# A change to a kernel

A Trainium2 kernel in raw Bass. Each change is traced through the code before it is run; then its result is given, and at the end why.

## The inputs

From the reference program:

~~~python
D_MODEL = 1024
BATCH = 1
SEQ = 512
DEPTH = 2
CHUNK = 64
Q_BLOCK = 128
EPS = 1e-6
NEG_INF = -1e30
MLA_HEADS = 8
QK_NOPE = 64
QK_ROPE = 32
V_HEAD = 64
Q_LORA = 256
KV_LORA = 128
ROPE_THETA = 10000.0
MLA_WIDTH = MLA_HEADS * V_HEAD
POOL_WINDOWS = (2, 4, 8, 16)
POOL_GROUPS = 4
POOL_GROUP_DIM = 64
POOL_WIDTH = POOL_GROUPS * POOL_GROUP_DIM
POOL_MAX_WIN = 16
SGU_BLOCK = 128
SGU_GROUPS = 4
SGU_GROUP_DIM = 64
SGU_WIDTH = SGU_GROUPS * SGU_GROUP_DIM
CONV_K = 3
CONV_WIDTH = 256
N_BRANCH = 4
D_FF = ((8 * D_MODEL + 3 * 256 - 1) // (3 * 256)) * 256
IN_SIZES = (Q_LORA, KV_LORA, QK_ROPE, POOL_WIDTH, SGU_WIDTH, SGU_WIDTH,
            CONV_WIDTH, CONV_WIDTH, CONV_WIDTH, N_BRANCH * D_MODEL)
IN_WIDTH = sum(IN_SIZES)
DEPTH_2 = 1
GRID_W = 64
CTX_LEN = 256
NA_HEADS = 8
NA_HEAD_DIM = 64
NA_WIN_ROWS = 8
NA_WIN_COLS = 16
GLA_HEADS = 4
GLA_DK = 64
GLA_DV = 128
GLA_GATE_RANK = 16
GLA_GATE_TAU = 16.0
GLA_LOG_ALPHA_MIN = -1.0
GLA_CHUNK = 64
N_MOD = 6
def setup_inputs(seed=0):
    out = dict(first_inputs(seed))
    for name, value in second_inputs(seed + 1).items():
        if name != "x":
            out[name + "_2"] = value
    return out
def setup_inputs(seed=0):
    import zlib
    import numpy as np
    out = dict(_drawn_inputs(seed))
    spreads = {}
    factors = {'g_cq': 7.263,
     'g_ckv': 4.575,
     'ctx_2': 5.787,
     'c_ctx_2': 3.493,
     'b_mod_2': 6.276,
     'norm1_g_2': 8.0,
     'norm2_g_2': 8.0,
     'na_q_norm_g_2': 8.0,
     'na_k_norm_g_2': 8.0,
     'na_rpb_2': 8.0,
     'gla_w_alpha_2': 6.223,
     'gla_b_alpha_2': 4.224,
     'gla_norm_g_2': 8.0,
     'w_branch_na_2': 2.981}
    for name, (base, spread) in spreads.items():
        noise = np.random.default_rng([zlib.crc32(name.encode()), seed]).standard_normal(out[name].shape)
        drawn = base * np.exp(spread * noise) if base else spread * noise
        out[name] = __import__('jax').numpy.asarray(drawn.astype(out[name].dtype))
    for name, factor in factors.items():
        out[name] = (out[name] * factor).astype(out[name].dtype)
    return out
~~~

## The kernel

This version passes the check below. Parts that the changes do not touch are left out, as marked.

~~~python
import numpy as np
import concourse.bass as bass
from concourse import mybir
from contextlib import ExitStack
F32 = mybir.dt.float32
F32R = mybir.dt.float32r
ALU = mybir.AluOpType
ACT = mybir.ActivationFunctionType
AXX = mybir.AxisListType.X
P, S, D, KT, TT = 128, 512, 1024, 8, 4
DEPTH, HEADS, FT, CTX = 2, 8, 22, 256
EPS = 1e-6
SCALE_MLA = (64 + 32) ** -0.5
BL = 140
B_CQ, B_KR, B_PIN, B_SU, B_SV, B_CVC, B_CVX, B_CVB = 0, (3, 5), (4, 6), 7, 9, 11, 13, 16
B_UQN, B_UQR, B_UKV, B_HEAD, B_BRA, B_OUT, B_FFN, B_DOWN = 15, 18, 19, 20, 52, 64, 72, 116
# ... lines 17 to 19 left out
        ("bra", (4, 4, 4, 4, 0, 0, 0, 0)), ("out", (2, 2, 2, 2, 0, 0, 0, 0)), ("ffn", (11, 11, 11, 11, 0, 0, 0, 0)),
        ("down", (2, 2, 2, 2, 0, 0, 0, 0))]
FIRST_USE, _t = {}, [0] * 8
for _name, _n in USES:
# ... lines 24 to 29 stand in the diff
B2 = DEPTH * BL
N_EARLY = 25
B2_NA, B2_BRA, B2_OUT, B2_FFN = B2 + N_EARLY, B2 + N_EARLY + 12, B2 + N_EARLY + 24, B2 + N_EARLY + 32
EARLY_2 = [(n, None) for n in ("lr_c", "kgc0", "zc0", "zc1")]
# ... lines 34 to 75 left out
G_PRE_MIX, G_CQ, G_CKV, POOL_SCALE, G_SGU, CONV_W, G_POST_MIX, G_PRE_FFN, G_POST_FFN = 0, 8, 10, 11, 13, 15, 21, 29, 37
W_POOL, W_SGU, B_SGU, N_PARAM = 45, 45 + 256, 45 + 256 + 512, 45 + 256 + 512 + 256
C_IDENT, C_ONES, C_ROPE, C_INV, C_WIN, C_EPS, C_MASKQ, C_MASKK, N_CONST = 0, 128, 256, 768, 800, 802, 803, 931, 1059
class Count:
    def __init__(self, sem):
        self.sem, self.base, self.n, self.outer = sem, 0, 0, []
# ... lines 82 to 93 left out
def build(nc, io):
    NB = io["weights"].shape[0]
    ctx = ExitStack()
    with ctx:
        top = [((nc.sbuf_base + 63) // 64) * 64]
        def at(name, shape, offset, dt=F32):
            return nc.alloc_sbuf_tensor_at(name, shape, dt, offset=offset)
# ... lines 101 to 106 left out
        resid = keep("resid", [P, KT, S])
        act_hi_at, act_lo_at = top[0], top[0] + KT * S * 4
        act_hi, act_lo = keep("act_hi", [P, KT, S], F32R), keep("act_lo", [P, KT, S], F32R)
        w_raw = keep("w_raw", [P, 2, 1024])
        w_hi, w_lo = keep("w_hi", [P, 2, 1024], F32R), keep("w_lo", [P, 2, 1024], F32R)
        tmp = keep("tmp", [P, 4, S])
# ... lines 113 to 144 left out
        mix, mix_end = region(phase)
# ... lines 146 to 150 left out
        early, _ = region(mix_end[0])
# ... lines 152 to 157 left out
        s_u, s_v = early("s_u", [P, 2, S]), early("s_v", [P, TT, 256])
        cv_b = early("cv_b", [P, 2, S])
        cv_z = early("cv_z", [P, 2, 2 + S])
# ... lines 161 to 166 stand in the diff
        v_st = late("v_st", [P, TT, 2, 64])
        q_st = at("q_st", [100, 2, S], (nc.sbuf_usable_end - 4096) // 64 * 64)
        oa_hi, oa_lo = at("oa_hi", [P, 4, S], phase, F32R), at("oa_lo", [P, 4, S], phase + 8192, F32R)
        merge, _ = region(mrg_at)
        mrg_hi, mrg_lo = at("mrg_hi", [P, KT, S], phase + 16384, F32R), merge("mrg_lo", [P, KT, S], F32R)
        raw_hi, raw_lo = at("raw_hi", [P, KT, S], phase, F32R), at("raw_lo", [P, KT, S], phase + KT * S * 4, F32R)
        rows, rows_pos = region(phase)
        f_hi = at("f_hi", [P, FT, S], rows_pos[0], F32R)
        f_lo = at("f_lo", [P, FT, S], rows_pos[0] + FT * S * 4, F32R)
        y = at("y", [P, KT, S], act_hi_at)
        mod_acc = at("mod_acc", [P, 32, P], act_lo_at)
# ... lines 178 to 181 left out
        squares = [spread[:, 4 * j:4 * j + 4, :].rearrange("p j c -> p (j c)") for j in range(2)]
        sum_sq = tmp[:, 2, :]
        rstd_row, root_row = squares
# ... lines 185 to 223 left out
        ident, ones = const[:, C_IDENT:C_IDENT + P], const[:, C_ONES:C_ONES + P]
# ... lines 225 to 230 left out
        def col(start, j):
            return params[:, start + j:start + j + 1]
        bank = [ctx.enter_context(nc.psum_tensor(f"bank{i}", [P, 512], F32)) for i in range(8)]
        def sem(name):
            return ctx.enter_context(nc.semaphore(name))
        const_loaded, params_loaded = sem("const_loaded"), sem("params_loaded")
        x_loaded = [sem(f"x_loaded{k}") for k in range(KT)]
        raw_loaded = [sem("raw_loaded0"), sem("raw_loaded1")]
        hi_split, blocks_split, blocks_done = sem("hi_split"), sem("blocks_split"), sem("blocks_done")
        bank_free = [sem(f"bank_free{b}") for b in range(8)]
        x_ready = sem("x_ready")
        y_sq, y_sum, root_done, spread_done, bc_done = (sem(n) for n in (
            "y_sq", "y_sum", "root_done", "spread_done", "bc_done"))
        x_sq, x_summed, x_root = sem("x_sq"), sem("x_summed"), sem("x_root")
        t_ready, hi_ready, lo_ready = sem("t_ready"), sem("hi_ready"), sem("lo_ready")
# ... lines 246 to 276 left out
            sem(n) for n in ("k_rope_2", "q_rope_2", "k_root", "k_spread", "q_root", "o_root", "o_spread", "att_ready",
                             "y_t", "y_hi_ready", "y_lo_ready"))
        bias_loaded = [sem(f"bias_loaded{j}") for j in range(4)]
        na_scored, na_negmax, na_prob_ready, na_normed, na_turned, na_prob_t_ready, na_pv, na_o_hi = (
# ... lines 281 to 286 stand in the diff
                eng.wait_ge(blocks_done, BLOCK_OF[name])
            else:
                eng.wait_ge(part_done, PART_OF[name])
        def read_out(eng, name):
# ... lines 291 to 297 left out
        def _(sp):
            weights = io["weights"]
            mods = io["mods"]
            def load(b, j):
                sp.wait_ge(blocks_split, b + 1)
                sp.dma_start(w_raw[:, j, :], weights[b]).then_inc(raw_loaded[j], 16)
            for k in range(KT):
                sp.dma_start(resid[:, k, :], io["x"][k]).then_inc(x_loaded[k], 16)
# ... lines 306 to 316 left out
            with sp.Fori(B2 // 2, NB // 2) as i:
                for j in range(2):
                    load(2 * i + j, j)
            for b in range(NB // 2 * 2, NB):
                load(b, b % 2)
        @block.gpsimd
        def _(pool):
            def split(b, j):
                nc.gpsimd.tensor_tensor(w_hi[:, j, :], w_raw[:, j, :], one[:, 0:1].to_broadcast([P, 1024]), ALU.mult)\
                    .then_inc(hi_split, 1)
                pool.wait_ge(hi_split, b + 1)
                nc.gpsimd.tensor_tensor(w_lo[:, j, :], w_raw[:, j, :], w_hi[:, j, :].bitcast(F32),
                                        ALU.subtract).then_inc(blocks_split, 1)
            nc.gpsimd.memset(one[:, 0:1], 1.0).then_inc(blocks_split, 1)
            nc.gpsimd.memset(one[:, 1:2], 1.0).then_inc(blocks_split, 1)
            pool.wait_ge(blocks_split, 2)
# ... lines 333 to 343 stand in the diff
                split(b, b % 2)
        @block.tensor
        def _(pe):
            mm = nc.tensor.matmul
# ... lines 348 to 358 left out
            def free(b, n):
                pe.wait_ge(bank_free[b], n + 1)
# ... lines 361 to 366 left out
            def y_norm_last(n):
                pe.wait_ge(y_sq, 8 * n + 8)
                for tt in range(TT):
                    last = mm(bank[7][:, 0:4], squares[1][:, tt * P:tt * P + P], pick[:, 3 - tt:7 - tt], start=False,
                              stop=(tt == TT - 1))
                last.then_inc(y_sum, 1)
            def keep_warm(n):
                for _ in range(n):
                    mm(bank[5][:, :], ones, rope, start=True, stop=True)
            def y_norm_spread(n):
                pe.wait_ge(spread_done, n + 1)
                mm(bank[6][:, :], ones, squares[0], start=True, stop=True).then_inc(bc_done, 1)
# ... lines 379 to 384 stand in the diff
                    if between is not None:
                        between(k)
            def high_parts(out, slot, tile, rows_hi, rows_lo, start):
                mm(out, w_hi[:, slot, tile * P:tile * P + P], rows_hi, start=start, stop=False)
# ... lines 389 to 391 left out
            def block_product(b, out, slot, rows_hi, rows_lo, ks, start=True, stop=True, norm=None, each=None):
                pe.wait_ge(hi_split, b + 1)
                for t, k in enumerate(ks):
                    high_parts(out, slot, t, rows_hi[:, k, :], rows_lo[:, k, :], start and t == 0)
                    if each is not None:
                        each(k)
                if norm is not None:
                    y_norm_first(norm)
                take(b)
# ... lines 401 to 406 stand in the diff
                pe.wait_ge(hi_split, b + 1)
                for k in range(KT):
                    pe.wait_ge(raw_hi_ready, k + 1)
                    mm(out, w_hi[:, slot, k * P:k * P + P], raw_hi[:, k, :], start=(k == 0), stop=False)
# ... lines 411 to 417 left out
            def half_full(b, out, slot, half):
                if half == 0:
                    pe.wait_ge(hi_split, b + 1)
                    for k in range(KT):
                        mm(out, w_hi[:, slot, k * P:k * P + P], act_hi[:, k, :], start=(k == 0), stop=False)
                    for k in range(4):
                        mm(out, w_hi[:, slot, k * P:k * P + P], act_lo[:, k, :], start=False, stop=False)
                else:
                    for k in range(4, KT):
                        mm(out, w_hi[:, slot, k * P:k * P + P], act_lo[:, k, :], start=False, stop=False)
                    take(b)
# ... lines 429 to 435 stand in the diff
                for k in range(KT):
                    pe.wait_ge(lo_ready, lo0 + k + 1)
# ... lines 438 to 445 stand in the diff
            def shift_sums(j, slot):
                pe.wait_ge(shift_ready, 2)
                for w in (w_hi, w_lo):
                    for k in range(KT):
                        last = mm(bank[4][:, j * 2:j * 2 + 2], w[:, slot, k * P:k * P + P], shift_parts[:, k, :],
                                  start=(w is w_hi and k == 0), stop=(w is w_lo and k == KT - 1))
                return last
            def first_from_raw(b0, odd):
                for j in range(4):
                    b, slot, ks = b0 + j, (j + odd) % 2, range(KT - 1 if j == 0 else KT)
# ... lines 456 to 467 left out
                    if j == 0:
                        x_norm_sum(2 * DEPTH + 1, KT - 1)
# ... lines 470 to 472 left out
            def ffn(b0, lo0, ordinal, down_ordinal, f0, odd=0, norm=None, post_norm=None, ahead=None,
                    within=None, from_raw=False):
                def pairs(i, js):
                    for j in js:
                        free(j, ordinal(j) + i)
                        full(b0 + 4 * i + j, bank[j][:, :], (j + odd) % 2)
                for j in range(2):
                    free(j, ordinal(j))
                if from_raw:
                    for j in (2, 3):
# ... lines 483 to 490 stand in the diff
                    pe.wait_ge(hi_split, b + 1)
                    for k in range(KT):
                        pe.wait_ge(lo_ready, lo0 + k + 1)
                        high_parts(bank[0][:, :], odd % 2, k, act_hi[:, k, :], act_lo[:, k, :], k == 0)
                    take(b)
                    for k in range(KT):
                        last = low_part(bank[0][:, :], odd % 2, k, act_hi[:, k, :], k == KT - 1)
                    last.then_inc(blocks_done, 1)
                    pairs(1, (1, 2, 3))
                with pe.Fori(2 if from_raw else 1, FT // 2) as i:
                    pairs(i, range(4))
                for i in range(2):
                    for m in range(4):
                        if ahead is not None:
                            ahead(4 * i + m)
                        free(m, down_ordinal(m) + i)
                        for part in range(3):
                            pe.wait_ge(f_lo_ready, f0 + 2 + (16 if part < 2 else FT))
                            block_product(b0 + 2 * FT + 12 * i + 3 * m + part, bank[m][:, :], (3 * m + part + odd) % 2,
# ... lines 510 to 512 left out
            def merging(l, b_bra, which, at, odd=0):
                at_hi, at_lo, _, _, _, _, heads_from = at
                with pe.Fori(0, 2) as i:
                    for pr in range(2):
                        b0 = b_bra + 6 * i + 3 * pr
# ... lines 518 to 528 left out
            def w_out(l, b_out, which, at, odd=0, norm=None, then=None):
                _, _, _, _, m_hi, m_lo, _ = at
                for m in range(KT):
# ... lines 532 to 538 left out
                    else:
                        block_product(b_out + m, bank[m % 4][:, :], (m + odd) % 2, m_hi, m_lo, range(KT),
                                      norm=norm if m == KT - 1 else None)
# ... lines 542 to 573 left out
            for k in range(KT):
                if k in SQUARED_BY_ACT:
                    pe.wait_ge(x_sq, SQUARED_BY_ACT.index(k) + 1)
                else:
                    pe.wait_ge(x_sq_odd, k // 2 + 1)
                mm(bank[7][:, :], ones, tmp[:, k % 4, :], start=(k == 0), stop=(k == KT - 1)).then_inc(x_summed, 1)
# ... lines 580 to 583 left out
            for l in range(DEPTH):
# ... lines 585 to 592 left out
                for u, b in ((4, B_PIN[0]), (5, B_PIN[1]), (6, B_SU), (7, B_SU + 1)):
                    if u < 6:
                        k_r(u - 4)
                    if u == 5:
                        out = early_bank(u)
                        pe.wait_ge(hi_split, BL * l + b + 1)
                        for k in range(KT):
                            pe.wait_ge(lo_ready, 16 * l + k + 1)
# ... lines 601 to 686 left out
                with pe.Fori(0, HEADS // 2) as i:
                    for s in range(2):
                        h = 8 * l + 2 * i + s
                        b0 = BL * l + B_HEAD + 8 * i + 4 * s
# ... lines 691 to 738 left out
                ffn(BL * l + B_FFN, 16 * l + 8, lambda b: use("ffn", b, 0, l), lambda b: use("down", b, 0, l), FT * l,
                    norm=2 * l + 1, post_norm=2 * l + 1, ahead=context_sums if l == DEPTH - 1 else None,
                    within=first_mods if l == DEPTH - 1 else None)
                if l < DEPTH - 1:
# ... lines 743 to 748 left out
                    outs = [bank[0][:, :], bank[1][:, :]]
# ... lines 750 to 904 left out
            def in_tiles(p):
                pe.wait_ge(qk_ready, 2 * p + 2)
                for d in range(2):
                    c = 2 * d + p
                    decayed = (cum if d == 0 else la)
                    outs = [take_bank(f"att{2 * p + s}_{d}") for s in range(2)]
# ... lines 911 to 918 left out
            def outputs(p, between=None):
# ... lines 920 to 923 left out
                outs = [take_bank(f"o{2 * p + s}") for s in range(2)]
# ... lines 925 to 989 left out
            def na_scores(n):
# ... lines 991 to 994 left out
                ends = k_na[:, p, 0:S].rearrange("p (a t) -> p a t", t=64)[:, 0:8:7, :]
# ... lines 996 to 1120 left out
        def _(act):
# ... lines 1122 to 1181 left out
            def merging(l, b_bra, which, at):
                at_hi, _, gates, _, m_hi, _, _ = at
                with act.Fori(0, 2) as i:
                    for pr in range(2):
                        b0 = b_bra + 6 * i + 3 * pr
# ... lines 1187 to 1190 left out
                        for j in range(2):
                            m = 4 * i + 2 * pr + j
                            act.wait_ge(mrg_ready, 8 * l + m + 1)
                            run(m_hi[:, m, :], bank[2 + j][:, :], ACT.Copy).then_inc(mrg_hi_ready, 1)
# ... lines 1195 to 1201 left out
            def raw_high(l, k):
                run(raw_hi[:, k, :], resid[:, k, :], ACT.Copy, scale=g_pre[:, k:k + 1]).then_inc(raw_hi_ready, 1)
            act.wait_ge(g_pre_loaded, 16)
            for k in range(KT):
                act.wait_ge(x_ready, k + 1)
                if k in SQUARED_BY_ACT:
                    if k >= 4:
                        act.wait_ge(x_summed, k - 4 + 1 + 2)
                    run(tmp[:, k % 4, :], resid[:, k, :], ACT.Square).then_inc(x_sq, 1)
                if k < 4:
                    raw_high(0, k)
                elif k > 4:
                    run(bank[k - 3][:, :], resid[:, k - 1, :], ACT.Copy, scale=g_pre[:, k - 1:k]).then_inc(x_in_bank, 1)
                    act.wait_ge(x_in_bank, k - 4)
                    run(raw_hi[:, k - 1, :], bank[k - 3][:, :], ACT.Copy).then_inc(raw_hi_ready, 1)
            run(bank[5][:, :], resid[:, KT - 1, :], ACT.Copy, scale=g_pre[:, KT - 1:KT]).then_inc(x_in_bank, 1)
            act.wait_ge(x_in_bank, 4)
            run(raw_hi[:, KT - 1, :], bank[5][:, :], ACT.Copy).then_inc(raw_hi_ready, 1)
# ... lines 1220 to 1222 left out
            for l in range(DEPTH):
                x_norm(2 * l)
                act.wait_ge(x_ready, 16 * l + 8)
                act.dma_start(params[:, :], io["params"][l]).then_inc(params_loaded, 16)
                act.wait_ge(x_rstd, l + 1)
                run(bank[6][:, :], rstd_row, ACT.Copy).then_inc(x_bc, 1)
                apply_hi(l)
                for u in range(3):
                    act.wait_ge(bank_free[u], use("early", u, 0, l) + 2)
                    run(tmp[:, u, :], cq_raw[:, u, :], ACT.Square).then_inc(cq_sq, 1)
                for u in (5,):
                    act.wait_ge(blocks_done, BL * l + B_PIN[u - 4] + 1)
                    run(pin[:, u - 4, 16:], bank[EARLY_BANK[u]][:, :], ACT.Copy).then_inc(bank_free[EARLY_BANK[u]], 1)
                act.wait_ge(cq_ss, l + 1)
                run(root_c[:, 0:4], bank[7][:, 0:4], ACT.Sqrt, bias=eps, scale=1.0 / 256)
                run(root_c[:, 4:8], bank[7][:, 4:8], ACT.Sqrt, bias=eps, scale=1.0 / 128).then_inc(cq_root, 1)
                for u in (6, 7):
                    act.wait_ge(blocks_done, BL * l + B_SU + u - 5)
                    run(s_u[:, u - 6, :], bank[EARLY_BANK[u]][:, :], ACT.Copy).then_inc(bank_free[EARLY_BANK[u]], 1)
                act.wait_ge(blocks_done, BL * l + B_SV + 2)
                for tt in range(TT):
                    run(cv_b[:, tt // 2, tt % 2 * 256:tt % 2 * 256 + 256], bank[tt][:, 0:256], ACT.Square, accum_out=ss_v[:, tt:tt + 1])
                    run(s_v[:, tt, :], bank[tt][:, 0:256], ACT.Copy).then_inc(bank_free[tt], 1)
                for u in range(8, 12):
                    evacuated(u, l)
                run(root_v[:, :], ss_v[:, :], ACT.Sqrt, bias=eps, scale=1.0 / 256).then_inc(sv_root, 1)
                for j in range(3):
                    act.wait_ge(cqn_t, 3 * l + j + 1)
                    run(br_hi[:, j, :], cq_raw[:, j, :], ACT.Copy).then_inc(cqn_hi, 1)
                for u in (12, 13):
                    act.wait_ge(blocks_done, BL * l + B_CVC + u - 11)
                    run(cv_c[:, u % 2, :], bank[EARLY_BANK[u]][:, :], ACT.Copy).then_inc(bank_free[EARLY_BANK[u]], 1)
                act.wait_ge(blocks_done, BL * l + B_UQN + 1)
                for m in range(4):
                    u = 16 + m
                    run(q_nope[:, m, :], bank[EARLY_BANK[u]][:, :], ACT.Copy).then_inc(bank_free[EARLY_BANK[u]], 1)
                for u in (20, 21):
                    act.wait_ge(blocks_done, BL * l + B_CVB + u - 19)
                    run(cv_b[:, u % 2, :], bank[EARLY_BANK[u]][:, :], ACT.Copy).then_inc(bank_free[EARLY_BANK[u]], 1)
                for j in range(2):
                    act.wait_ge(conv_ready, 2 * l + j + 1)
                    run(br_hi[:, 4 + j, :], bank[6 + j][:, :], ACT.Copy).then_inc(br_hi_ready, 1)
                for m in range(4):
                    u = K_NOPE_USE[m]
                    act.wait_ge(k_nope_done, 4 * l + m + 1)
                    run(k_nope[:, m, :], bank[EARLY_BANK[u]][:, :], ACT.Copy).then_inc(bank_free[EARLY_BANK[u]], 1)
# ... lines 1269 to 1277 left out
                for c in range(2):
                    act.wait_ge(sgu_ready, 2 * l + c + 1)
                    run(br_hi[:, 2 + c, :], bank[EARLY_BANK[36 + c]][:, :], ACT.Copy).then_inc(br_hi_ready, 1)
                with act.Fori(0, HEADS // 2) as i:
                    for s in range(2):
                        h = 8 * l + 2 * i + s
                        b0 = BL * l + B_HEAD + 8 * i + 4 * s
                        def sigmoid(j):
                            act.wait_ge(blocks_done, b0 + j + 1)
# ... lines 1287 to 1292 left out
                        for qt in range(TT):
                            keys, at_p = (qt + 1) * P, qt * (qt + 1) // 2 * P
                            act.wait_ge(negmax_ready, 4 * h + qt + 1)
                            run(prob[:, at_p:at_p + keys], bank[4 + qt][:, 0:keys], ACT.Exp,
                                bias=negmax[:, qt:qt + 1], scale=SCALE_MLA,
# ... lines 1298 to 1301 left out
                        for kt, at_t in ((1, 512), (2, 896)):
                            act.wait_ge(prob_turned, 4 * h + kt + 1)
                            run(prob_t[:, s, at_t:at_t + (TT - kt) * P], bank[4 + kt][:, 0:(TT - kt) * P],
                                ACT.Copy).then_inc(prob_t_ready, 1)
                    act.wait_ge(pv_done, 4 * l + i + 1)
                    run(oa_hi[:, i, :], bank[3][:, :], ACT.Copy).then_inc(oa_hi_ready, 1)
                merging(l, BL * l + B_BRA, use, merge_1)
# ... lines 1309 to 1317 stand in the diff
                    act.dma_start(second[:, :], io["second"]).then_inc(second_loaded, 16)
                ffn_scaled(BL * l + B_FFN, lambda b: use("ffn", b, 0, l), FT * l)
                act.dma_start(g_pre[:, :], io["g_pre"][l + 1]).then_inc(g_pre_loaded, 16)
                rows_out(2 * l + 1, BL * l + B_DOWN, 3, context_norm if l == DEPTH - 1 else None)
                if l < DEPTH - 1:
                    act.wait_ge(g_pre_loaded, 16 * (l + 1) + 16)
                    for k in range(KT):
                        act.wait_ge(x_ready, 16 * l + 16 + k + 1)
                        raw_high(l + 1, k)
                        act.wait_ge(x_summed, 8 * (2 * l + 2) + k + 1)
                        run(squares[k % 2], resid[:, k, :], ACT.Square).then_inc(x_sq, 1)
                else:
                    def context_out(k):
# ... lines 1331 to 1336 left out
                        act.wait_ge(x_ready, 16 * l + 16 + k + 1)
# ... lines 1338 to 1344 left out
            def apply_hi_mod(n, shift, src=lambda k: tmp[:, k % 4, :]):
                for k in range(KT):
                    act.wait_ge(t_ready, 8 * (DEPTH + n) + k + 1)
                    run(act_hi[:, k, :], src(k), ACT.Identity, bias=mod(shift, k)).then_inc(hi_ready, 1)
# ... lines 1349 to 1362 left out
            run(la[:, :, :], la[:, :, :], ACT.Ln, bias=ones[:, 0:1]).then_inc(ln_ready, 1)
# ... lines 1364 to 1367 left out
            for m in range(4):
# ... lines 1369 to 1375 left out
                run(grid(k_na[:, m, 0:S]), raster, ACT.Copy, scale=sec(S_NAK)).then_inc(bank_free[BANK_OF[f"kn{m}"]], 1)
# ... lines 1377 to 1380 left out
            def values_turned(m):
                ready(act, f"vtc{m}")
                run(v_na[:, 0:4, m * P:m * P + P], bank[BANK_OF[f"vt{m}"]][:, :].rearrange("p (t d) -> p t d", t=4),
                    ACT.Copy).then_inc(bank_free[BANK_OF[f"vt{m}"]], 1)
                run(v_na[:, 4:6, m * P:m * P + P],
                    bank[BANK_OF[f"vtc{m}"]][:, 0:CTX].rearrange("p (t d) -> p t d", t=2),
                    ACT.Copy).then_inc(bank_free[BANK_OF[f"vtc{m}"]], 1)
            for m in range(4):
# ... lines 1389 to 1391 left out
                run(grid(v_feat[:, m % 2, 0:S]), bank[BANK_OF[f"vn{m}"]][:, :].rearrange("p (r g c) -> p r g c", r=8, g=8),
                    ACT.Copy).then_inc(bank_free[BANK_OF[f"vn{m}"]], 1)
# ... lines 1394 to 1399 left out
            for j, c in enumerate((0, 2, 1, 3)):
                start, end = (cum, la) if c < 2 else (la, cum)
                act.wait_ge(exps_ready, j + 1)
                run(k_inv[:, c, :], start[:, c, 0:S], ACT.Exp, scale=-1.0).then_inc(exp_step, 1)
# ... lines 1404 to 1431 left out
            for m in range(4):
# ... lines 1433 to 1435 left out
                run(grid(q_na[:, m, :]), raster, ACT.Copy, scale=sec(S_NAQ)).then_inc(bank_free[BANK_OF[f"qn{m}"]], 1)
# ... lines 1437 to 1453 left out
            def y_high(h):
                read_out(act, f"ob{h}")
                run(y_hi[:, h, :], o_gla[:, h, :], ACT.Copy).then_inc(y_hi_ready, 1)
            def na_exp(n):
                for s in range(2):
                    j = 2 * (n % 2) + s
                    act.wait_ge(na_negmax, 2 * n + s + 1)
                    run(na_prob[:, n % 2, s, :], bank[4 + 2 * (n % 2) + s][:, :], ACT.Exp, bias=negmax[:, j:j + 1],
                        scale=q_scale[:, 2 * (n // 4) + s, n % 4:n % 4 + 1],
# ... lines 1463 to 1497 left out
            for k in range(KT):
                act.wait_ge(bank_free[k % 4], use_2("out", k % 4, k // 4, 0) + 2)
                act.wait_ge(x_summed, 8 * (2 * DEPTH + 1) + k + 1)
                run(squares[k % 2], resid[:, k, :], ACT.Square).then_inc(x_sq, 1)
                run(raw_hi[:, k, :], resid[:, k, :], ACT.Copy, scale=gain2[:, k:k + 1]).then_inc(raw_hi_ready, 1)
            x_norm(2 * DEPTH + 1)
            apply_hi_mod(1, M_SHIFT2, lambda k: bank[5 + k % 2][:, :])
            for q in range(2):
# ... lines 1506 to 1510 left out
                run(f_hi[:, q, :], tmp[:, 2 + q, :], ACT.Copy).then_inc(f_hi_ready, 1)
            ffn(B2_FFN, lambda b: use_2("ffn", b, 0, 0), FT * DEPTH)
            for k in range(KT):
                act.wait_ge(bank_free[k % 4], use_2("down", k % 4, k // 4, 0) + 2)
                act.dma_start(io["out"][k], resid[:, k, :]).then_inc(stored, 16)
            act.wait_ge(stored, 16 * KT)
        @block.vector
        def _(dve):
# ... lines 1519 to 1524 left out
            def y_squares(n, each=None):
                for t in range(KT):
# ... lines 1527 to 1531 left out
                    if t == 0:
                        v.tensor_copy(sum_sq, squares[0]).then_inc(y_sum, 1)
                    else:
                        dve.wait_ge(y_sum, 8 * n + t + 2)
                        v.tensor_tensor(sum_sq, sum_sq, squares[t % 2], ALU.add).then_inc(y_sum, 1)
# ... lines 1537 to 1549 left out
            def apply(l):
                def low(k):
                    dve.wait_ge(hi_ready, 16 * l + k + 1)
                    v.tensor_tensor(act_lo[:, k, :], bank[NORM_BANK[k % 3]][:, :], act_hi[:, k, :].bitcast(F32),
                                    ALU.subtract).then_inc(lo_ready, 1)
                for k in range(KT):
                    if k >= 3:
                        dve.wait_ge(lo_ready, 16 * l + k - 2)
                    v.scalar_tensor_tensor(bank[NORM_BANK[k % 3]][:, :], resid[:, k, :], g_pre[:, k:k + 1], bank[6][:, :],
# ... lines 1559 to 1561 left out
                    if k in (2, 4):
                        latent(l, k // 2)
                low(KT - 1)
# ... lines 1565 to 1570 stand in the diff
                                       ALU.mult, ALU.subtract).then_inc(raw_lo_ready, 1)
            def add_rows(gains, x0, then=None):
                def scaled(k):
                    if k >= 4:
                        dve.wait_ge(x_ready, x0 + k - 3)
                    step.inc(v.scalar_tensor_tensor(tmp[:, k % 4, :], y[:, k, :], col(gains, k), bank[6][:, :],
                                                    ALU.mult, ALU.mult))
                    return step.value()
                there = scaled(0)
                for k in range(KT):
                    following = scaled(k + 1) if k < KT - 1 and then is None else None
                    dve.wait_ge(step.sem, there)
                    v.tensor_tensor(resid[:, k, :], resid[:, k, :], tmp[:, k % 4, :], ALU.add).then_inc(x_ready, 1)
                    if then is not None:
                        following = scaled(k + 1) if k < KT - 1 else None
                        then(k)
                    there = following
            def ffn_scaled(rstd_there, b0, ordinal, f0):
                with dve.Fori(0, FT // 2) as i:
                    for j in range(2):
                        dve.wait_ge(blocks_done, b0 + 4 * i + 2 * j + 1)
# ... lines 1592 to 1595 left out
                        dve.wait_ge(blocks_done, b0 + 4 * i + 2 * j + 2)
                        v.tensor_tensor(tmp[:, 2 + j, :], bank[2 * j + 1][:, :], rstd_row, ALU.mult)\
                            .then_inc(bank_free[2 * j + 1], 1)
                        dve.wait_ge(bank_free[2 * j + 1], ordinal(2 * j + 1) + i + 2)
# ... lines 1600 to 1602 left out
                        v.tensor_tensor(f_lo[:, 2 * i + j, :], tmp[:, 2 + j, :], f_hi[:, 2 * i + j, :].bitcast(F32),
                                        ALU.subtract).then_inc(f_lo_ready, 1)
            def ffn(b0, ordinal, f0):
                def one(i, j):
                    dve.wait_ge(blocks_done, b0 + 4 * i + 2 * j + 2)
                    dve.wait_ge(bank_free[2 * j], ordinal(2 * j) + i + 2)
# ... lines 1609 to 1612 left out
                    v.tensor_tensor(f_lo[:, 2 * i + j, :], tmp[:, 2 + j, :], f_hi[:, 2 * i + j, :].bitcast(F32),
                                    ALU.subtract).then_inc(f_lo_ready, 1)
# ... lines 1615 to 1617 left out
            def merging(l, b_bra, which, at):
                at_hi, at_lo, gates, sums, m_hi, m_lo, _ = at
                with dve.Fori(0, 2) as i:
                    step.enter(i, 4)
                    for pr in range(2):
                        b0 = b_bra + 6 * i + 3 * pr
                        for j in range(2):
# ... lines 1625 to 1628 left out
                            else:
                                dve.wait_ge(blocks_done, b0 + 3)
# ... lines 1631 to 1633 left out
                            v.tensor_tensor(out, sums[:, m, :], out, ALU.add).then_inc(mrg_ready, 1)
                        for j in range(2):
                            m = 4 * i + 2 * pr + j
                            dve.wait_ge(mrg_hi_ready, 8 * l + m + 1)
                            v.tensor_tensor(m_lo[:, m, :], bank[2 + j][:, :], m_hi[:, m, :].bitcast(F32),
                                            ALU.subtract).then_inc(bank_free[2 + j], 1)
# ... lines 1640 to 1664 left out
            def context_scaled():
                dve.wait_ge(second_loaded, 16)
                dve.wait_ge(mods_first, 1)
                for at in (0, 24):
                    v.tensor_copy(mod_sb[:, 1, at:at + 8], bank[5][:, at:at + 8]).then_inc(mod_copied, 1)
# ... lines 1670 to 1718 left out
            for l in range(DEPTH):
# ... lines 1720 to 1825 left out
                for j in range(2):
                    dve.wait_ge(br_hi_ready, 6 * l + 1 + j)
                    v.tensor_tensor(br_lo[:, 4 + j, :], bank[6 + j][:, :], br_hi[:, 4 + j, :].bitcast(F32),
                                    ALU.subtract).then_inc(br_lo_ready, 1)
                stage_qk(0, (1,))
                for c in range(2):
                    dve.wait_ge(br_hi_ready, 6 * l + 3 + c)
                    b = EARLY_BANK[34 + c]
                    v.scalar_tensor_tensor(br_lo[:, c, :], bank[b][:, :], col(POOL_SCALE, c), br_hi[:, c, :].bitcast(F32),
                                           ALU.mult, ALU.subtract).then_inc(br_lo_ready, 1)
# ... lines 1836 to 1844 left out
                for c in range(2):
                    dve.wait_ge(br_hi_ready, 6 * l + 5 + c)
                    b = EARLY_BANK[36 + c]
                    v.tensor_tensor(br_lo[:, 2 + c, :], bank[b][:, :], br_hi[:, 2 + c, :].bitcast(F32),
                                    ALU.subtract).then_inc(br_lo_ready, 1)
# ... lines 1850 to 1854 left out
                def head_pair(i, more):
                    for s in range(2):
                        h = 8 * l + 2 * i + s
                        b0 = BL * l + B_HEAD + 8 * i + 4 * s
# ... lines 1859 to 1874 left out
                        for j in range(3):
                            if j < 2:
                                dve.wait_ge(branch_done, 2 * h + j + 1)
                            else:
                                dve.wait_ge(blocks_done, b0 + 4)
# ... lines 1880 to 1897 left out
                    v.tensor_tensor(oa_lo[:, i, :], bank[3][:, :], oa_hi[:, i, :].bitcast(F32), ALU.subtract)\
# ... lines 1899 to 1901 left out
                with dve.Fori(0, HEADS // 2 - 1) as i:
# ... lines 1903 to 1907 left out
                dve.wait_ge(mrg_lo_ready, 8 * l + 8 + 2)
                y_squares(2 * l)
                y_norm(2 * l)
                for m in range(4):
# ... lines 1912 to 1920 stand in the diff
                def beside(t):
                    if l < DEPTH - 1 or t < KT - 1:
                        modulation(l, range(3 * t, 3 * t + 3))
                    if l == DEPTH - 1 and t == 5:
# ... lines 1925 to 1944 left out
            dve.wait_ge(x_ready, 16 * DEPTH + 8)
            def apply_mod(a, gain, shift):
                def low(k):
                    if a == 2 * DEPTH and k == 0:
                        dve.wait_ge(mods_done, DEPTH)
                    dve.wait_ge(hi_ready, 8 * a + k + 1)
                    v.scalar_tensor_tensor(act_lo[:, k, :], tmp[:, k % 4, :], mod(shift, k),
                                           act_hi[:, k, :].bitcast(F32), ALU.add, ALU.subtract).then_inc(lo_ready, 1)
                for k in range(KT):
                    if k >= 4:
                        dve.wait_ge(lo_ready, 8 * a + k - 3)
# ... lines 1956 to 1966 left out
            def rope_2(name, name_s, dst, signal):
# ... lines 1968 to 1973 left out
                for m in range(2):
                    read_out(dve, f"{name_s}{m}")
                    v.tensor_tensor(dst[:, m, :], dst[:, m, :], tmp[:, 2 + m, :], ALU.add).then_inc(signal, 1)
            dve.wait_ge(lo_ready, 8 * (2 * DEPTH + 1))
# ... lines 1978 to 2022 left out
            for j, c in enumerate((0, 2, 1, 3)):
                end, p = (la if c < 2 else cum), c % 2
                dve.wait_ge(exps_done, j + 1)
                v.tensor_tensor(end[:, c, 0:S], end[:, c, 0:S], k_g[:, p, :], ALU.mult)
                v.tensor_tensor(end[:, c, S:], end[:, c, S:], k_gc[:, p, :], ALU.mult).then_inc(kend_ready, 1)
# ... lines 2028 to 2105 left out
            def na_rows(n):
                p, b = divmod(n, 4)
                for s in range(2):
                    j, scores = 2 * (n % 2) + s, bank[4 + 2 * (n % 2) + s]
                    slot = 2 * (p % 2) + s
                    scale, unscale = (t[:, 2 * p + s, b:b + 1] for t in (q_scale, q_unscale))
# ... lines 2112 to 2357 left out
def kernel(**inputs):
# ... lines 2359 to 2377 left out
    io = {k: nc.dram_tensor(k, v.shape, F32, kind="ExternalInput").ap() for k, v in arrays.items()}
    io["out"] = nc.dram_tensor("out", (KT, P, S), F32, kind="ExternalOutput").ap()
# ... lines 2380 to 2382 left out
~~~

## The check

Each version is built for the chip and then run in the instruction-level simulator with its race detector on. The run must end, and the outputs must be finite and agree with the reference within bounds. A version can fail by a data race, a semaphore race, a deadlock, NaN or inf, wrong values, a read of memory that it has not written, or a refusal by the build. The simulator fills memory that was never written with NaN and refuses most reads of bytes that still belong to an earlier tile.

## Change 1, to the kernel above

~~~diff
--- before.py
+++ after.py
@@ -24,6 +24,7 @@
     FIRST_USE[_name] = tuple(_t)
     _t = [a + b for a, b in zip(_t, _n)]
 BANK_USES = tuple(_t)
+ROW_BANK = (4, 7)
 NORM_BANK = (4, 5, 7)
 SQUARED_BY_ACT = (0, 2, 4, 6, 7)
 Q_ROPE_USE, K_NOPE_USE = (22, 23, 24, 28), (25, 26, 27, 29)
@@ -161,6 +162,7 @@
         rope_scr = early("rope_scr", [64, 2, S])
         late, late_pos = region(mix_end[0])
         acc = late("acc", [P, KT, S])
+        row_squares = at("row_squares", [P, KT, S], mix_end[0])
         gate = late("gate", [P, 3, S])
         mrg_at = late_pos[0]
         prob, prob_t = late("prob", [P, 1280]), late("prob_t", [P, 2, 1280])
@@ -281,6 +283,7 @@
             sem(n) for n in ("na_scored", "na_negmax", "na_prob_ready", "na_normed", "na_turned", "na_prob_t_ready",
                              "na_pv", "na_o_hi"))
         na_half = sem("na_half")
+        row_scaled, row_in_bank = sem("row_scaled"), sem("row_in_bank")
         k_squares, q_squares, o_squares = sem("k_squares"), sem("q_squares"), sem("o_squares")
         def ready(eng, name):
             if name in BLOCK_OF:
@@ -333,11 +336,22 @@
             for j in range(2):
                 pool.wait_ge(raw_loaded[j], 16)
                 split(j, j)
-            with pool.Fori(1, NB // 2) as i:
-                for j in range(2):
-                    pool.wait_ge(raw_loaded[j], 16 * i + 16)
-                    pool.wait_ge(blocks_done, 2 * i + j - 1)
-                    split(2 * i + j, j)
+            def split_pairs(first, end):
+                with pool.Fori(first, end) as i:
+                    for j in range(2):
+                        pool.wait_ge(raw_loaded[j], 16 * i + 16)
+                        pool.wait_ge(blocks_done, 2 * i + j - 1)
+                        split(2 * i + j, j)
+            def add_scaled_rows(l):
+                for k in range(KT):
+                    pool.wait_ge(row_scaled, 8 * l + k + 1)
+                    nc.gpsimd.tensor_tensor(resid[:, k, :], resid[:, k, :], tmp[:, k % 4, :], ALU.add)\
+                        .then_inc(x_ready, 1)
+            ends = [(BL * l + B_FFN) // 2 + 1 for l in range(DEPTH)]
+            for l in range(DEPTH):
+                split_pairs(ends[l - 1] if l else 1, ends[l])
+                add_scaled_rows(l)
+            split_pairs(ends[-1], NB // 2)
             for b in range(NB // 2 * 2, NB):
                 pool.wait_ge(raw_loaded[b % 2], 16 * (b // 2 + 1))
                 pool.wait_ge(blocks_done, b - 1)
@@ -379,6 +393,9 @@
             def x_norm_sum(n, k):
                 pe.wait_ge(x_sq, 8 * n + k + 1 - KT + len(SQUARED_BY_ACT))
                 mm(bank[7][:, :], ones, squares[k % 2], start=(k == 0), stop=(k == KT - 1)).then_inc(x_summed, 1)
+            def x_norm_from_squares(n):
+                pe.wait_ge(x_summed, 8 * n + KT - 1 + 2)
+                mm(bank[7][:, :], ones, row_squares[:, KT - 2, :], start=True, stop=True).then_inc(x_summed, 1)
             def x_norm_sums(n, between=None):
                 for k in range(KT):
                     x_norm_sum(n, k)
@@ -401,6 +418,8 @@
                 for t, k in enumerate(ks):
                     last = low_part(out, slot, t, rows_hi[:, k, :], stop and k == ks[-1])
                 last.then_inc(blocks_done, 1)
+            def full_each(b, out, slot, each):
+                block_product(b, out, slot, act_hi, act_lo, range(KT), each=each)
             def full(b, out, slot, rows=(act_hi, act_lo)):
                 block_product(b, out, slot, rows[0], rows[1], range(KT))
             def full_first(b, out, slot):
@@ -429,7 +448,7 @@
                     for k in range(KT):
                         last = low_part(out, slot, k, act_hi[:, k, :], k == KT - 1)
                     last.then_inc(blocks_done, 1)
-            def first_two(b, outs, lo0, slot, signal=True, norm=None):
+            def first_two(b, outs, lo0, slot, signal=True):
                 take(b)
                 take(b + 1)
                 lasts = [None, None]
@@ -438,8 +457,6 @@
                     for j in range(2):
                         lasts[j] = product(outs[j], (slot + j) % 2, k, act_hi[:, k, :], act_lo[:, k, :], k == 0,
                                            k == KT - 1)
-                    if norm is not None:
-                        x_norm_sum(norm, k)
                 if signal:
                     for last in lasts:
                         last.then_inc(blocks_done, 1)
@@ -483,8 +500,11 @@
                         free(j, ordinal(j))
                     first_from_raw(b0, odd)
                 else:
-                    first_two(b0, [bank[0][:, :], bank[1][:, :]], lo0, odd, norm=norm)
-                    pairs(0, (2, 3))
+                    first_two(b0, [bank[0][:, :], bank[1][:, :]], lo0, odd)
+                    pairs(0, (2,))
+                    free(3, ordinal(3))
+                    full_each(b0 + 3, bank[3][:, :], (3 + odd) % 2,
+                              lambda k: x_norm_from_squares(norm) if k == 3 else None)
                 if from_raw:
                     b = b0 + 4
                     free(0, ordinal(0) + 1)
@@ -1309,9 +1329,14 @@
                 rows_out(2 * l, BL * l + B_OUT, 1)
                 for k in range(KT):
                     act.wait_ge(x_ready, 16 * l + 8 + k + 1)
-                    run(act_hi[:, k, :], resid[:, k, :], ACT.Copy, scale=col(G_PRE_FFN, k)).then_inc(hi_ready, 1)
-                    act.wait_ge(x_summed, 8 * (2 * l + 1) + k + 1)
-                    run(squares[k % 2], resid[:, k, :], ACT.Square).then_inc(x_sq, 1)
+                    if k >= 2:
+                        act.wait_ge(lo_ready, 16 * l + 8 + k - 1)
+                    run(bank[ROW_BANK[k % 2]][:, :], resid[:, k, :], ACT.Copy, scale=col(G_PRE_FFN, k))\
+                        .then_inc(row_in_bank, 1)
+                    act.wait_ge(row_in_bank, 8 * l + k + 1)
+                    run(act_hi[:, k, :], bank[ROW_BANK[k % 2]][:, :], ACT.Copy).then_inc(hi_ready, 1)
+                for k in range(KT):
+                    run(row_squares[:, k, :], resid[:, k, :], ACT.Square).then_inc(x_sq, 1)
                 x_norm(2 * l + 1)
                 if l == DEPTH - 1:
                     act.dma_start(ctx_raw[:, :, :], io["ctx"]).then_inc(ctx_loaded, 16)
@@ -1565,6 +1590,14 @@
             def latent(l, u):
                 dve.wait_ge(blocks_done, BL * l + B_CQ + u + 1)
                 v.tensor_tensor(cq_raw[:, u, :], bank[u][:, :], rstd_row, ALU.mult).then_inc(bank_free[u], 1)
+            def squares_added(n):
+                for k in range(1, KT):
+                    dve.wait_ge(x_sq, 8 * n + k + 1 - KT + len(SQUARED_BY_ACT))
+                    if k > 1:
+                        dve.wait_ge(x_summed, 8 * n + k - 1 + 2)
+                    v.tensor_tensor(row_squares[:, KT - 2, :] if k == KT - 1 else bank[6][:, :],
+                                    row_squares[:, 0, :] if k == 1 else bank[6][:, :], row_squares[:, k, :],
+                                    ALU.add).then_inc(x_summed, 1)
             def raw_low(l, k):
                 dve.wait_ge(raw_hi_ready, 8 * l + k + 1)
                 v.scalar_tensor_tensor(raw_lo[:, k, :], resid[:, k, :], g_pre[:, k:k + 1], raw_hi[:, k, :].bitcast(F32),
@@ -1912,9 +1945,18 @@
                     dve.wait_ge(bank_free[m], use("out", m, 0, l) + 3)
                 def rows_low(k):
                     dve.wait_ge(hi_ready, 8 * (2 * l + 1) + k + 1)
-                    v.scalar_tensor_tensor(act_lo[:, k, :], resid[:, k, :], col(G_PRE_FFN, k),
-                                           act_hi[:, k, :].bitcast(F32), ALU.mult, ALU.subtract).then_inc(lo_ready, 1)
-                add_rows(G_POST_MIX, 16 * l + 8, rows_low)
+                    v.tensor_tensor(act_lo[:, k, :], bank[ROW_BANK[k % 2]][:, :], act_hi[:, k, :].bitcast(F32),
+                                    ALU.subtract).then_inc(lo_ready, 1)
+                for k in range(KT):
+                    if k >= 4:
+                        dve.wait_ge(x_ready, 16 * l + 8 + k - 3)
+                    v.scalar_tensor_tensor(tmp[:, k % 4, :], y[:, k, :], col(G_POST_MIX, k), bank[6][:, :],
+                                           ALU.mult, ALU.mult).then_inc(row_scaled, 1)
+                    if k >= 2:
+                        rows_low(k - 2)
+                for k in (KT - 2, KT - 1):
+                    rows_low(k)
+                squares_added(2 * l + 1)
                 rstd_there = x_norm_later(2 * l + 1)
                 ffn_scaled(rstd_there, BL * l + B_FFN, lambda b: use("ffn", b, 0, l), FT * l)
                 dve.wait_ge(f_lo_ready, FT * l + FT + 2)
~~~

### Trace

1. Hunks in order.
- `ROW_BANK = (4, 7)`: names two PSUM banks.
- `row_squares` [P, 8, 512] at `mix_end[0]`: 16384 bytes per partition, the address of `acc`.
- Semaphores `row_scaled` and `row_in_bank`.
- Pool: the split loop is cut at `ends`, with `add_scaled_rows(l)` between the parts. It touches `resid`, `tmp`, `x_ready`.
- PE: `x_norm_from_squares` makes one product from `row_squares[:, 6, :]` into bank 7.
- PE: `full_each`; `first_two` loses `norm`; `ffn` runs the sum inside block b0+3.
- ACT: scaled rows go to bank 4 or 7, then to `act_hi`; the squares go to `row_squares`.
- DVE: `squares_added` (bank 6, `x_summed`), `rows_low` from the bank, and an inlined loop in place of `add_rows`.

2. Split ranges. With `BL = 140` and `B_FFN = 72`, `ends[0] = 72//2+1 = 37` and `ends[1] = 212//2+1 = 107`. The ranges 1..36, 37..106 and 107..NB//2-1 are contiguous, so no block is skipped or doubled.

3. Can Pool block with a split still owed? Before the first adds it has split blocks 2..73. The last split, i=36, j=1, waits `blocks_done` 72, which means blocks 0..71 are finished. Block 71 is the last of `w_out` (64..71). `first_two` needs blocks 72 and 73, both split. Block 74 waits `blocks_done` 73, which could not come before `lo_ready` anyway. PE asks for nothing later while Pool adds, so no cycle forms here. Layer 1 has the same shape with 212 and 213.

4. The row handshake, l=0. DVE issues scaled 0, 1, 2, then `rows_low(0)`, scaled 3, `rows_low(1)`, scaled 4. Pool add 0 waits `row_scaled` 1 and raises `x_ready` to 9. ACT k=0 waits 9, writes bank 4, waits `row_in_bank` 1, and writes `act_hi[0]`. `rows_low(0)` waits `hi_ready` 9. Scaled 4 waits `x_ready` 8+4-3 = 9, so add 0 has read `tmp[0]`. Scaled 7 waits 12, so add 3 has read `tmp[3]`. ACT k=2 waits `lo_ready` 8+2-1 = 9, one past the eight of `apply`, which is `rows_low(0)`. ACT k=7 waits 14, which is `rows_low(5)`, the last reader of bank 7. `rows_low(6)` and `(7)` follow the loop. Every wait has an earlier producer.

5. Aliases: `y` sits at `act_hi_at`. Can ACT overwrite `y[k]` before scaled k reads it? `act_hi[k]` follows `x_ready` of row k, which follows Pool's wait on `row_scaled` 8l+k+1, attached to the reader itself. Ordered per row.

6. `x_ready` now has two incrementing engines. Pool gives 16l+9..16l+16. The later DVE `add_rows` gives the next eight, and DVE first passed `rows_low(7)`, which descends from Pool's eighth increment through ACT. Pool's next set waits on a DVE `row_scaled` of layer l+1. So a threshold cannot be met by the wrong engine's increment. The same chain orders the `resid` writes, and `x_sq` waits order DVE's later writes behind ACT's square reads.

7. `x_summed` carries an offset of 2: the first norm's `k - 4 + 1 + 2` shows it. For n=1 the count starts at 10. DVE add k=1 makes 11, k=2 waits 8+1+2 = 11, and k=7 waits 16 and makes 17. PE waits `8*n + KT - 1 + 2` = 17 and makes 18, the same total as eight old products. `x_sq` thresholds: n=1, k=1 gives 8+2-8+5 = 7, which is the five first-norm squares plus two. k=7 gives 13. Correct for `row_squares[k]`.

8. Is DVE's first increment ordered after PE's last of norm 2l? ACT consumed that norm before layer work began, and the `x_sq` increments are later on ACT. Closed by `dve.wait_ge(x_sq, ...)`.

9. `squares_added` operands: k=1 reads two SBUF rows; k=2..6 read bank 6 and an SBUF row; k=7 reads bank 6 and writes `row_squares[:, 6, :]`, which add 6 read and which k=7's wait covers. Only one PSUM input appears, as the Trainium skill's PSUM page requires, and outputs are fp32. Bank 6 formerly held the broadcast that scaled rows read; scaled 7 precedes row 7's `x_ready`, and hence all of ACT's squares. There is no live reader when k=1 overwrites it.

10. Bank 7: PE's product could collide with `rows_low(7)` or ACT's copy. `first_two` waits `lo_ready` lo0+8 first, and `rows_low(7)` itself waited for ACT's copy. Earlier, `y_norm` used bank 7, but its chain ends in the broadcast that scaled 0 needs. Bank 4 was used by attention; the printed `w_out` and merging lines use banks 0..3, and `keep_warm` uses bank 5. `context_sums` comes with `ahead`, during the down blocks. While ACT fills one of banks 4 and 7, DVE reads the other, or waits.

11. PE stall inside block 75: `each(3)` runs after k=3 of the high parts and waits on DVE adds, which need ACT squares. Those need `x_ready` and the other waits of ACT's row loop before them (`lo_ready`, `row_in_bank`). ACT's `x_norm(2l+1)` comes after its squares, and DVE's `x_norm_later` after its adds. Block 76 needs bank 0 freed with rstd, after block 75. No cycle. The group open in bank 3 is untouched by `start=True` in bank 7, since the skill's PSUM page confines the clearing to one bank.

12. `row_squares` lifetime. `acc` is last read in merging, before `w_out`. The new bytes are written after row 7's add and read by PE before rstd exists. `f_hi`/`f_lo` writes need rstd; the `ctx_raw` and `second` DMAs follow `x_norm(2l+1)`; `raw_hi` follows the next `x_ready`. What SP loads for `mods`, and into which `rows` buffers, is left out; those printed writers that could overlap come later.

13. Removed items. `add_rows`' `step` counts go, but `Count` tracks values itself, and the new loop uses `row_scaled`. `first_two`'s `norm` had its only printed use in `ffn`; other callers are left out. `squares[k % 2]` is no longer written here; the next norm's waits use the unchanged total 8(2l+2)+2. GpSimd's add touches SBUF only.

14. Forecast: no failing line is found. The riskiest new access is the bank 4/7 ping-pong, closed by `act.wait_ge(lo_ready, 16 * l + 8 + k - 1)` and the `hi_ready` wait in `rows_low`. What remains open is the unseen `mods` buffers against `row_squares`. The version should pass.

Verdict before the run: it passes the check (chance of passing: 77 in 100).

### Result

The version passed the check. It also gave the right result on a Trainium2 chip.

## Why change 1 passed

A near version failed with a data race:

~~~text
PsumBankConflict: PSUM bank conflict (core 0): DVE WRITE(bank5) and the earlier PE WRITE(bank5) both use PSUM bank 5, partitions 0-31, and nothing orders them: the earlier instruction is PE instruction #1910 and engine DVE is only synchronized with PE instructions through #1907.
Prior Instruction I-1875 :  PE Matmult out=[dt.float32@bank5_set:[[512, 128], [1, 512]]] in=[dt.float32@const_57_set+256:[[1059, 128], [1, 512]], dt.float32@const_57_set+128:[[1059, 128], [1, 128]]] start_tensor_calc=True stop_tensor_calc=True tile_size=(128, 128) tile_position=(0, 0) 
[cut]
~~~

From that version to this one:

~~~diff
--- before.py
+++ after.py
@@ -1596,6 +1596,6 @@
                     if k > 1:
                         dve.wait_ge(x_summed, 8 * n + k - 1 + 2)
-                    v.tensor_tensor(row_squares[:, KT - 2, :] if k == KT - 1 else bank[5][:, :],
-                                    row_squares[:, 0, :] if k == 1 else bank[5][:, :], row_squares[:, k, :],
+                    v.tensor_tensor(row_squares[:, KT - 2, :] if k == KT - 1 else bank[6][:, :],
+                                    row_squares[:, 0, :] if k == 1 else bank[6][:, :], row_squares[:, k, :],
                                     ALU.add).then_inc(x_summed, 1)
             def raw_low(l, k):
~~~

One place that the near version shows to be easy to break is the PSUM bank that holds the running sum in `squares_added`. The code uses `bank[6][:, :]`. Its previous PE writer is likely `mm(bank[6][:, :], ones, squares[0], ...).then_inc(bc_done, 1)`. Every scaled row reads that broadcast (`bank[6][:, :], ALU.mult, ALU.mult`), so DVE must already be ordered after that product. The DVE wait on `bc_done` is in lines left out. Those scaled reads precede the adds on the same engine, and the adds wait on `x_sq`, which ACT raises only after row 7's `x_ready`.

The near version put the sum in `bank[5]`. `keep_warm` writes that bank with `mm(bank[5][:, :], ones, rope, ...)` and no `then_inc`. The message matches this product: its inputs are const+256 (`C_ROPE`) and const+128 (`C_ONES`). The message gives the writer as PE #1910, while DVE is synchronized only through #1907. The `keep_warm` calls are in lines left out, so which call it was is not shown.

The rule comes from the message and from the Trainium skill's PSUM page: two engines on one bank and quadrant must be ordered. Only the bank number changed between the versions. The version with bank 6 also gave the right result on the chip.

The trace in hindsight. The forecast was right. Step 9 decided it: bank 6 was last the broadcast that the scaled rows read, and those reads are done before the adds begin. It weighed only readers there. The order after PE's write to bank 6 is implied by the scaled reads, not argued. Step 10 noted that `keep_warm` uses bank 5, the fact behind the near version's failure, but did not connect it to the choice in `squares_added`. Step 14 named banks 4 and 7 as riskiest; the near run shows that the partial-sum bank was a risk too.

Steps 10, 12 and 13 rested partly on left-out lines: earlier bank 4 use, the `mods` buffers and other `first_two` callers. The pass settles those doubts for this version.

To carry over. When a change gives a second engine a PSUM bank for scratch, list every PE product into that bank, warm-up products without an increment included, and find the wait that orders the last one before the new write.
